# A change to a kernel

A Trainium2 kernel in raw Bass. Each change is traced through the code before it is run; then its result is given, and at the end why.

## The inputs

From the reference program:

~~~python
D_MODEL = 1024
BATCH = 1
SEQ = 512
DEPTH = 1
N_MEM = 256
HEAD_DIM = 64
ATTN_WIDTH = D_MODEL // 2
CONV_WIDTH = D_MODEL // 4
XATTN_WIDTH = D_MODEL // 4
N_ATTN_HEADS = ATTN_WIDTH // HEAD_DIM
N_XATTN_HEADS = 4
XATTN_HEAD_DIM = XATTN_WIDTH // N_XATTN_HEADS
MIX_WIDTH = ATTN_WIDTH + CONV_WIDTH + XATTN_WIDTH
IN_PROJ_WIDTH = 3 * ATTN_WIDTH + 3 * CONV_WIDTH + XATTN_WIDTH
DILATED_PATTERNS = ((128, 1), (512, 4), (2048, 16))
CONV_K = 3
D_FF = 4 * D_MODEL
ROPE_THETA = 10000.0
EPS = 1e-6
NEG_INF = -1e30
GRID_W = 64
CTX_LEN = 256
N_MOD = 6
MLA_V = 128
MLA_HEADS = D_MODEL // MLA_V
MLA_NOPE = 128
MLA_ROPE = 64
MLA_QK = MLA_NOPE + MLA_ROPE
MLA_Q_RANK = 3 * D_MODEL // 4
MLA_KV_RANK = D_MODEL // 4
MLA_WIDTH = MLA_HEADS * MLA_V
ROPE_BASE = 10000.0
Q_BLOCK = 128
HG_DK = 128
HG_HEADS = D_MODEL // HG_DK
HG_DV = D_MODEL // HG_HEADS
HG_FDIM = HG_HEADS * HG_DK
HG_WIDTH = HG_HEADS * HG_DV
HG_CHUNK = 64
N_EXPERTS = 32
TOP_K = 4
D_EXPERT = D_MODEL
def setup_inputs(seed=0):
    out = dict(first_inputs(seed))
    for name, value in second_inputs(seed + 1).items():
        if name != "x":
            out[name + "_2"] = value
    return out
def setup_inputs(seed=0):
    import zlib
    import numpy as np
    out = dict(_drawn_inputs(seed))
    spreads = {}
    factors = {'g_conv_out': 2.922,
     'g_xattn_out': 2.709,
     'ctx_2': 8.0,
     'c_ctx_2': 5.487,
     'b_mod_2': 4.014,
     'norm_mix_g_2': 8.0,
     'mla_q_norm_g_2': 8.0,
     'w_q_b_2': 5.348,
     'mla_kv_norm_g_2': 8.0,
     'hg_lb_logits_2': 8.0,
     'hg_norm_g_2': 8.0,
     'norm_ffn_g_2': 6.242,
     'b_router_2': 35.258,
     'b_gate_up_2': 55.432,
     'b_down_2': 200.0,
     'final_norm_g_2': 26.611}
    for name, (base, spread) in spreads.items():
        noise = np.random.default_rng([zlib.crc32(name.encode()), seed]).standard_normal(out[name].shape)
        drawn = base * np.exp(spread * noise) if base else spread * noise
        out[name] = jnp.asarray(drawn.astype(out[name].dtype))
    for name, factor in factors.items():
        out[name] = (out[name] * factor).astype(out[name].dtype)
    return out
~~~

## The kernel

This version passes the check below. Parts that the changes do not touch are left out, as marked.

~~~python
import numpy as np
import concourse.bass as bass
from concourse import mybir
from contextlib import ExitStack
P = 128
D = 1024
DC = D // P
T = 512
TT = T // P
M = 256
TA = T + M
AC = TA // P
DFF = 4096
HEADS1, DH1 = 8, 64
EPS = 1e-6
NEG = -1e30
SLOT = 2048
RING = 5
N_EXP, TOPK = 32, 4
N_BLOCKS = T * TOPK // P + N_EXP
N_ROWS = (N_BLOCKS + 1) * P
MT = 24
MC = 1024
LEVELS = 7
C_Q, C_KV, C_KR, C_HQ, C_ZF, C_ZB, C_V, C_G, C_P7, C_P8 = 0, 768, 1024, 1088, 2112, 3136, 4160, 5184, 6208, 7232
VECS = [("g_pre_mix", 8), ("g_mem", 8), ("conv_w", 6), ("g_attn_out", 4), ("g_conv_out", 2), ("g_xattn_out", 2),
# ... lines 27 to 29 left out
VEC_AT = {}
# ... lines 31 to 34 left out
N_VEC = _n
CONSTS = [("ident", P), ("ones", P), ("rot", P), ("band", T), ("levels", 15 * P // 4), ("reset", TA),
          ("inv_freq", 1), ("rot_sign", 1), ("axial_cos", T), ("axial_sin", T), ("tri", P), ("expert_no", N_EXP),
          ("block_no", N_BLOCKS), ("token_no", TT)]
CONST_AT = {}
# ... lines 40 to 43 left out
N_CONST = _n
def weight_tiles():
    out = []
    def cols(name, at, n, kc=DC, k0=0):
        out.append((name, k0, kc, [(at, n)], n))
# ... lines 49 to 75 left out
WT = weight_tiles()
NT = len(WT)
def build(nc, wt, xT, memT, ctxT, pos, vecs, consts, wr, br, wgu, bgu, wdn, bdn, out, hrows, tokof, yrows, blk_dram, dbg=None, stop=None):
    fp32, i32, u8 = mybir.dt.float32, mybir.dt.int32, mybir.dt.uint8
    ALU, ACT, AX = mybir.AluOpType, mybir.ActivationFunctionType, mybir.AxisListType
    F = ACT
    ctx = ExitStack()
    with ctx:
        def sb(name, cols, dt=fp32):
            return ctx.enter_context(nc.sbuf_tensor(name, [P, cols], dt))
        def sem(name):
            return ctx.enter_context(nc.semaphore(name))
        def v3(ap, n):
            return ap.rearrange("p (a b) -> p a b", a=n)
# ... lines 90 to 100 left out
        arena = sb("arena", 32000)
        G = ctx.enter_context(nc.psum_tensor("product_banks", [P, 2048], fp32))
        jb = [G[:, 512 * i:512 * i + 512] for i in range(4)]
        S = ctx.enter_context(nc.psum_tensor("score_banks", [P, 1024], fp32))
        PT = ctx.enter_context(nc.psum_tensor("turn_bank", [P, 512], fp32))
        PO = ctx.enter_context(nc.psum_tensor("out_bank", [P, 512], fp32))
        LB = [S[:, 0:512], S[:, 512:1024]]
        def const(name):
            k = dict(CONSTS)[name]
            return cst[:, CONST_AT[name]:CONST_AT[name] + k]
        def vcol(name, i=0, n=1):
            return vec[:, VEC_AT[name] + i:VEC_AT[name] + i + n]
# ... lines 113 to 115 left out
            def __init__(self, at=0):
                self.at = at
            def take(self, cols, n=None):
                a = arena[:, self.at:self.at + cols]
                self.at += cols
                assert self.at <= 32000, self.at
                return v3(a, n) if n else a
        A = Area()
# ... lines 124 to 141 left out
        A = Area(mark_h)
        mix_out = A.take(DC * T, DC)
        ffn = A.take(DFF // P * T, DFF // P)
        A = Area()
# ... lines 146 to 149 left out
        A = Area(mark2)
# ... lines 151 to 159 left out
        A = Area(mark2)
# ... lines 161 to 168 left out
        cum = A.take(2 * TA, 2)
        qq = A.take(T)
        dlt = A.take(2 * TA, 2)
        E = A.take(2 * TA, 2)
        X = A.take(2 * T, 2)
# ... lines 174 to 179 left out
        A = Area(mark2)
        mout2 = A.take(DC * T, DC)
        mw = arena[:, 0:MT * MC].rearrange("p (a b) -> p a b", a=MT)
        A = Area(MT * MC)
# ... lines 184 to 246 left out
        s_vec = sem("vector_step")
# ... lines 248 to 261 left out
        s_ec = sem("decay_exps")
# ... lines 263 to 267 left out
        s_d = sem("level_difference")
        s_e = sem("level_exps")
        s_x = sem("level_operand")
# ... lines 271 to 313 left out
        def tile_ap(t):
            _, _, kc, _, n = WT[t]
            s = t % RING
            return v3(ring[:, s * SLOT:s * SLOT + kc * n], kc)
# ... lines 318 to 320 left out
        def next_tile():
            state["tile"] += 1
            return state["tile"] - 1
        def pair(stage, groups, evacs):
            pairs.append((groups, evacs))
            stages.setdefault(stage, [len(pairs) - 1, len(pairs)])[1] = len(pairs)
# ... lines 327 to 340 left out
        def token_pair(stage, t, src, tiles, wcols, n, dst):
            groups, evacs = [], []
            for i, j in enumerate(tiles):
                w = tile_ap(t)
                mm = [(t, src[:, k, P * j:P * j + P], wcols(w, k)) for k in range(WT[t][2])]
                groups.append([(mm, P, 0, n)])
                evacs.append((dst[i], F.Copy, 1.0, 0.0, P, n))
            pair(stage, groups, evacs)
# ... lines 349 to 401 left out
        def head_part(t, part, src, width):
            w = tile_ap(t)
            return [([(t, w[:, k, P * part:P * part + P], src[:, k, 0:width]) for k in range(DC)], P, 0, width)]
        def head_values(t, tiles):
            w = tile_ap(t)
            return [([(t, ha[:, k, P * j:P * j + P], w[:, k, 0:P]) for k in range(DC)], P, P * i, P) for i, j in enumerate(tiles)]
# ... lines 408 to 410 left out
            def to(dst, func=F.Copy, cols=T):
                return (dst, func, 1.0, 0.0, P, cols)
# ... lines 413 to 428 left out
        def products_in(n):
            return sum(len(mm) for parts in pairs[n][0] for mm, _, _, _ in parts)
        def filled(stage, weights, i):
            a, b = stages[stage]
            total = sum(products_in(n) for n in range(a, b))
            done = total * sum(weights[:i + 1]) // sum(weights)
            n, left = a, done
            while n < b and products_in(n) <= left:
                left -= products_in(n)
                n += 1
            return done, n
        UNIT8, UNIT16, UNIT32 = [1] * 8, [1] * 16, [1] * 32
        HEAD_SLOTS = [18, 4, 13, 2] + [2] * 14 + [5]
        NORMS = [("pre_mix", x, 8, T), ("mem", mem, 8, M), ("attn", yatt, 4, T), ("conv", yconv, 2, T),
                 ("xattn", yxa, 2, T), ("post_mix", mix_out, 8, T), ("pre_mlp", x, 8, T), ("post_mlp", mix_out, 8, T),
                 ("mix2", x, 8, T), ("ctx", cx, 8, M), ("qin", qin, 6, T), ("ckv_lat", ckv, 2, T),
                 ("ckv_ctx", ckv[:, :, T:TA], 2, M)]
        NORMS += [(f"head{n}", osb.unsqueeze(1), 1, T) for n in range(8)]
        NORMS += [("ffn2", x, 8, T), ("final", x, 8, T)]
        NI = {n[0]: i for i, n in enumerate(NORMS)}
        chunk0 = [sum(n[2] for n in NORMS[:i]) for i in range(len(NORMS))]
        UNITS = []
# ... lines 451 to 458 left out
        U_X = len(UNITS)
# ... lines 460 to 465 left out
        U_M = len(UNITS)
# ... lines 467 to 479 left out
        ROPES = [(q1[:, c, :], cosT, sinT, P) for c in range(4)] + [(k1[:, c, :], cosT, sinT, P) for c in range(4)]
# ... lines 481 to 484 left out
        level_half = [P >> (i + 1) for i in range(LEVELS)]
        SEQ = [[4, 5, 0, 1, 2, 3], [5, 4, 3, 2, 1, 0]]
        tab_i = tab.bitcast(i32)
        desti_u = desti.bitcast(mybir.dt.uint32)
        NORM_FINAL = 13
        block = ctx.enter_context(nc.Block())
        @block.sync
        def _(sp):
# ... lines 493 to 501 left out
            if dbg is None:
# ... lines 503 to 510 left out
                def load_expert(e, b):
# ... lines 512 to 515 left out
                    for t in range(MT):
                        if b is not None:
                            sp.wait_ge(s_used, b * MT + (t + 1 - MT))
                        if t < 16:
                            k, hf = t % 8, t // 8
                            src = wgu[bass.ds(e, 1), P * k:P * k + P, MC * hf:MC * hf + MC]
                        else:
                            k = t - 16
                            src = wdn[bass.ds(e, 1), P * k:P * k + P, :]
                        sp.dma_start(mw[:, t, :], src.rearrange("a p n -> (a p) n")).then_inc(s_w[t], 16)
                load_expert(sp.value_load(tab_i[0:1, 0:1], min_val=0, max_val=N_EXP - 1), None)
                with sp.Fori(1, nb) as b:
                    load_expert(sp.value_load(tab_i[0:1, bass.ds(b, 1)], min_val=0, max_val=N_EXP - 1), b)
                sp.wait_ge(s_norm, NORM_FINAL)
                sp.dma_start(out, fin).then_inc(s_end, 16)
                sp.wait_ge(s_end, 16)
            if dbg is not None:
                sp.wait_ge(s_hg if stop == "hg" else s_res, 1 if stop == "x1" else 8 if stop == "hg" else 2)
                src = x if stop != "hg" else ymla
                sp.dma_start(dbg, src).then_inc(s_end, 16)
                sp.wait_ge(s_end, 16)
        @block.gpsimd
        def _(gp):
            gp.dma_start(ang.bitcast(i32), pos.partition_broadcast(P)).then_inc(s_pos, 16)
            gp.dma_start(mem, memT).then_inc(s_tok, 16)
            gp.memset(zeros, 0.0).then_inc(s_zero, 1)
            gp.wait_ge(s_zero, 1)
            gp.dma_start(tokof.rearrange("(p n) o -> p (n o)", p=P),
                         zeros.bitcast(i32)[:, 0:N_ROWS // P]).then_inc(s_yclear, 16)
            gp.wait_ge(s_res, 1)
            gp.dma_start(cx, ctxT).then_inc(s_tok, 16)
            if dbg is not None:
                return
            gp.wait_ge(s_hg, 8)
            gp.wait_ge(s_yclear, 16)
            gp.wait_ge(s_dest, 1)
            for i in range(TT):
                for k in range(TOPK):
                    j = TOPK * i + k
                    gp.indirect_dma_start(tokof, bass.IndirectOffsetOnAxis(desti_u[:, j:j + 1], 0),
                                          tokno.bitcast(i32)[:, i:i + 1], None).then_inc(s_scat, 16)
            gp.wait_ge(s_scat, 16 * TT * TOPK)
            gp.wait_ge(s_hst, 16 * TT)
            gp.wait_ge(s_tab, 1)
            nb = gp.value_load(tab_i[0:1, N_BLOCKS:N_BLOCKS + 1], min_val=T * TOPK // P, max_val=N_BLOCKS)
            gp.memset(held[0:1, :], 0.0).then_inc(s_held, 1)
            def hold_waits(n):
                gp.wait_ge(s_held, n)
                gp.tensor_tensor(held[0:1, :], zeros[0:1, 0:1], zeros[0:1, 0:1], ALU.add).then_inc(s_held, 1)
            def gather(row, count, holds=None):
                gp.dma_start(idx_in.bitcast(i32), tokof[bass.ds(row, P), :]).then_inc(s_tk, 16)
                gp.wait_ge(s_tk, count)
                if holds is not None:
                    hold_waits(holds)
                gp.indirect_dma_start(xg, None, hrows, bass.IndirectOffsetOnAxis(idx_in.bitcast(mybir.dt.uint32), 0)).then_inc(s_ga, 16)
            gather(0, 16)
            with gp.Fori(0, nb) as b:
                gp.wait_ge(s_brow, b * 32 + 32)
                gp.wait_ge(s_y, b + 1)
# ... lines 575 to 578 left out
                gather(b * P + P, b * 16 + 32, b * 2 + 2)
            gp.wait_ge(s_yst, nb * 16 + 32)
            for i in range(TT):
                for k in range(TOPK):
                    j = TOPK * i + k
                    if j == 0:
                        gp.wait_ge(s_used, nb * MT)
                        hold_waits(nb * 2 + 1)
                    if j >= 2:
                        gp.wait_ge(s_acc, j - 1)
# ... lines 589 to 591 left out
        def _(pe):
# ... lines 593 to 611 left out
            def products(stage):
                for _ in product_steps(stage):
                    pass
            class Filler:
                def __init__(self, stage, weights):
                    self.steps, self.stage, self.weights, self.done = product_steps(stage), stage, weights, 0
                def fill(self, i):
                    upto, _ = filled(self.stage, self.weights, i)
                    while self.done < upto:
                        next(self.steps)
                        self.done += 1
                    if i == len(self.weights) - 1:
                        next(self.steps, None)
            def norm(name):
                n = NI[name]
                _, _, nch, w = NORMS[n]
                for c in range(nch):
                    g = chunk0[n] + c
                    pe.wait_ge(s_sq, g + 1)
                    nc.tensor.matmul(PT[:, 0:w], ones, sq[:, g % 2, 0:w], start=(c == 0), stop=(c == nch - 1)).then_inc(s_mm, 1)
            def rope(r):
                buf, _, _, rows = ROPES[r]
                if r >= 2:
                    pe.wait_ge(s_rope, r - 1)
                pe.wait_ge(s_rot_in, 1)
                nc.tensor.matmul(LB[r % 2][0:rows, :], rot[0:rows, 0:rows], buf, start=True, stop=True).then_inc(s_rot, 1)
            def scores(u):
                U = UNITS[u]
                if u:
                    pe.wait_ge(s_exp, u)
                for grp in U["sc"]:
                    for i, (l, r, a, b) in enumerate(grp):
                        ins = nc.tensor.matmul(S[:, a:b], l, r, start=(i == 0), stop=(i == len(grp) - 1))
                ins.then_inc(s_sc, 1)
            def values(u):
                U = UNITS[u]
# ... lines 648 to 664 left out
            def attention(a, b, filler=None):
                scores(a)
                for u in range(a, b):
                    if u + 1 < b:
                        scores(u + 1)
                    if filler:
                        filler.fill(u - a)
                    values(u)
# ... lines 673 to 701 left out
            products("down")
            norm("post_mlp")
            if stop == "x1":
                return
            norm("mix2")
            norm("ctx")
            pe.wait_ge(s_norm, 8)
            products("in2")
            norm("qin")
            norm("ckv_lat")
            norm("ckv_ctx")
            pe.wait_ge(s_evac, stages["in2"][1])
            rope(8)
            pe.wait_ge(s_norm, 11)
            products("mla0")
            for g in range(4):
# ... lines 718 to 720 left out
                pe.wait_ge(s_rope, 11 + 2 * g)
                attention(U_M + 8 * g, U_M + 8 * g + 8, Filler(f"mla{g + 1}", UNIT8) if g < 3 else None)
            products("hg0")
            for n in range(8):
                m = n % 2
                filler = Filler(f"hg{n + 1}", HEAD_SLOTS) if n < 7 else None
                def fill(i):
                    if filler:
                        filler.fill(i)
                pe.wait_ge(s_evac, stages[f"hg{n}"][1])
                for d in range(2):
                    fill(2 * d)
                    if d == 0 and n:
                        norm(f"head{n - 1}")
                    pe.wait_ge(s_kd, 2 * n + d + 1)
                    for c in range(AC):
                        ins = nc.tensor.transpose(S[:, P * c:P * c + P], E[:, d, P * c:P * c + P], ident)
                    ins.then_inc(s_kt, 1)
                    fill(2 * d + 1)
                    pe.wait_ge(s_ktc, 2 * n + d + 1)
                    for j in range(5):
                        c = SEQ[d][j]
                        dst = PT[:, P * j:P * j + P] if j < 4 else LB[1][:, 256:384]
                        ins = nc.tensor.matmul(dst, kT[:, c, :], hv[:, c, P * m:P * m + P], start=True, stop=True)
                    ins.then_inc(s_ds, 1)
                    pe.wait_ge(s_st, 2 * n + d + 1)
                for L in range(15):
                    l = 15 * n + L
                    pe.wait_ge(s_x, l + 1)
                    if l >= 2:
                        pe.wait_ge(s_at, l - 1)
                    for c in range(TT):
                        cs_ = slice(P * c, P * c + P)
                        to = LB[L % 2][:, cs_]
                        if L < 14:
                            ins = nc.tensor.matmul(to, X[:, L % 2, cs_], X[:, L % 2, cs_], start=True, stop=True)
                        else:
                            nc.tensor.matmul(to, kk[:, 0, cs_], qq[:, cs_], start=True, stop=False)
                            ins = nc.tensor.matmul(to, kk[:, 1, cs_], qq[:, cs_], start=False, stop=True)
                    ins.then_inc(s_p, 1)
                    if L < 14:
                        fill(4 + L)
                pe.wait_ge(s_at, 15 * n + 15)
                for c in range(TT):
                    cs_ = slice(P * c, P * c + P)
                    nc.tensor.matmul(PO[:, cs_], St[:, 1 + c, :], qe[:, 0, cs_], start=True, stop=False)
                    nc.tensor.matmul(PO[:, cs_], St[:, 5 + 1 + (3 - c), :], qe[:, 1, cs_], start=False, stop=False)
                    ins = nc.tensor.matmul(PO[:, cs_], hv[:, c, P * m:P * m + P], At[:, cs_], start=False, stop=True)
                ins.then_inc(s_o, 1)
                fill(18)
            norm("head7")
            pe.wait_ge(s_hg, 8)
            products("out2")
            if dbg is not None:
                return
            norm("ffn2")
            pe.wait_ge(s_norm, 12)
            pe.wait_ge(s_route_w, 32)
            for i in range(TT):
                ts = slice(P * i, P * i + P)
# ... lines 781 to 799 left out
            pe.wait_ge(s_tab, 1)
            nb = pe.value_load(tab_i[0:1, N_BLOCKS:N_BLOCKS + 1], min_val=T * TOPK // P, max_val=N_BLOCKS)
            def turn(src, dst, signal):
                for c in range(4):
                    ins = nc.tensor.transpose(dst[:, P * c:P * c + P], src[:, P * c:P * c + P], ident)
                ins.then_inc(signal, 1)
# ... lines 806 to 809 left out
            with pe.Fori(0, nb) as b:
# ... lines 811 to 822 left out
                for k in range(DC):
# ... lines 824 to 838 left out
                    ins.then_inc(s_used, 1)
            pe.wait_ge(s_y, nb + 1)
            for i in range(TT):
                pe.wait_ge(s_acc, TOPK * i + TOPK)
# ... lines 843 to 849 left out
        def _(act):
            steps = [0]
            def link(ins):
                steps[0] += 1
                ins.then_inc(s_act, 1)
                act.wait_ge(s_act, steps[0])
            copied = [0]
            def evacuate(stage):
                evacuate_to(stages[stage][1])
            def evacuate_to(b):
                a, copied[0] = copied[0], b
                for n in range(a, b):
                    act.wait_ge(s_pair, n + 1)
                    for m, (dst, func, scale, bias, rows, cols) in enumerate(pairs[n][1]):
                        src = jb[2 * (n % 2) + m][0:rows, 0:cols]
                        if len(dst.shape) == 3:
                            src = v3(src, dst.shape[1])
                        ins = nc.scalar.activation(dst, src, func, bias=bias, scale=scale)
                    ins.then_inc(s_evac, 1)
            def norm_root(name):
                n = NI[name]
                w = NORMS[n][3]
                act.wait_ge(s_ms, n + 1)
                nc.scalar.activation(ms[:, 0:w], ms[:, 0:w], F.Sqrt).then_inc(s_rt, 1)
            def exps(u):
                U = UNITS[u]
                act.wait_ge(s_max, u + 1)
                src = masked[:, 0:U["nk"]] if U["mask"] is not None else S[:, 0:U["nk"]]
                scale = 1.0 if U["mask"] is not None else U["scale"]
                nc.scalar.activation(U["pr"][:, u % 2, 0:U["nk"]], src, F.Exp, bias=small[:, u % 2:u % 2 + 1], scale=scale,
                                     accum_out=small[:, 2 + u % 2:3 + u % 2]).then_inc(s_exp, 1)
            def attention(a, b, stage=None, weights=None):
                exps(a)
                for u in range(a, b):
                    U = UNITS[u]
# ... lines 885 to 887 left out
                    for g in range((nv + 3) // 4):
                        w = P * min(4, nv - 4 * g)
                        act.wait_ge(s_tr, turns0[u] + g + 1)
                        nc.scalar.activation(U["pt"][:, 512 * g:512 * g + w], PT[:, 0:w], F.Copy).then_inc(s_trc, 1)
                    if u + 1 < b:
                        exps(u + 1)
                    act.wait_ge(s_pv, u + 1)
                    nc.scalar.activation(U["dst"], PO[U["rows"], 0:P], F.Copy).then_inc(s_out, 1)
            act.wait_ge(s_zero, 1)
            for half in range(2):
                act.dma_start(yrows[:, 512 * half:512 * half + 512].rearrange("(p b) n -> p b n", p=P),
                              zeros.unsqueeze(1).broadcast_to([P, N_ROWS // P, 512])).then_inc(s_yst, 16)
            norm_root("pre_mix")
            norm_root("mem")
            act.wait_ge(s_ang, 1)
            nc.scalar.activation(sinT, trn, F.Sin).then_inc(s_sin, 1)
            act.wait_ge(s_ang, 2)
            nc.scalar.activation(cosT, ang, F.Sin).then_inc(s_sin, 1)
            act.wait_ge(s_silc, 1)
            nc.scalar.activation(small[:, 16:32], vcol("c_2", 0, 16), F.Sigmoid).then_inc(s_silc, 1)
            evacuate("in1")
# ... lines 909 to 916 left out
            evacuate("down")
            norm_root("post_mlp")
            if stop == "x1":
                return
            norm_root("mix2")
            norm_root("ctx")
            evacuate("in2")
            for n in ("qin", "ckv_lat", "ckv_ctx"):
                norm_root(n)
            evacuate("mla0")
            for g in range(4):
                attention(U_M + 8 * g, U_M + 8 * g + 8, f"mla{g + 1}" if g < 3 else None, UNIT8)
            act.wait_ge(s_lb, 1)
            nc.scalar.activation(small[:, 96:128], small[:, 96:128], F.Exp).then_inc(s_lbe, 1)
            evacuate("hg0")
            for n in range(8):
                m = n % 2
                def drain(i):
                    if n < 7:
                        if i == 0 and n:
                            act.wait_ge(s_hg, n)
                        evacuate_to(filled(f"hg{n + 1}", HEAD_SLOTS, i)[1])
                link(nc.scalar.activation(E[:, 0, 0:T], hq[:, m, :], F.Sigmoid))
                nc.scalar.activation(E[:, 1, 0:T], hg[:, m, :], F.Sigmoid).then_inc(s_sil, 1)
                for d in range(2):
                    act.wait_ge(s_f, 2 * n + d + 1)
                    link(nc.scalar.activation(lnA, lnA, F.Ln))
                    z = zs[:, 2 * d + m, :]
                    nc.scalar.activation(z, z, F.Ln).then_inc(s_ln, 1)
                    act.wait_ge(s_cum, 2 * n + d + 1)
                    link(nc.scalar.activation(E[:, d, :], dlt[:, d, :], F.Exp, scale=-1.0))
                    link(nc.scalar.activation(X[:, d, :], cum[:, d, 0:T], F.Exp))
                    ends = v3(cum[:, d, :], AC)[:, :, P - 1 if d == 0 else 0]
                    nc.scalar.activation(el[:, d, :], ends, F.Exp).then_inc(s_ec, 1)
                    if d == 0 and n:
                        norm_root(f"head{n - 1}")
                    drain(2 * d)
                    act.wait_ge(s_kt, 2 * n + d + 1)
                    nc.scalar.activation(kT.rearrange("p a b -> p (a b)"), S[:, 0:TA], F.Copy).then_inc(s_ktc, 1)
                    drain(2 * d + 1)
                for L in range(14):
                    l = 14 * n + L
                    act.wait_ge(s_d, l + 1)
                    hf = level_half[L % LEVELS]
                    fwd = L < LEVELS
                    dv = dlt[:, L % 2, 0:T].rearrange("p (b s) -> p b s", s=2 * hf)
                    ev = E[:, L % 2, 0:T].rearrange("p (b s) -> p b s", s=2 * hf)
                    up, lo = slice(hf, 2 * hf), slice(0, hf)
                    qh, kh = (up, lo) if fwd else (lo, up)
                    link(nc.scalar.activation(ev[:, :, qh], dv[:, :, qh], F.Exp))
                    nc.scalar.activation(ev[:, :, kh], dv[:, :, kh], F.Exp, scale=-1.0).then_inc(s_e, 1)
                    if L:
                        drain(3 + L)
                drain(17)
                act.wait_ge(s_o, n + 1)
                nc.scalar.activation(osb, PO[:, :], F.Copy).then_inc(s_osb, 1)
                drain(18)
            norm_root("head7")
            evacuate("out2")
            if dbg is not None:
                return
            norm_root("ffn2")
            act.wait_ge(s_top, 1)
            for i in range(TT):
                ins = nc.scalar.activation(prob[:, 4 * i:4 * i + 4], top8[:, i, 0:4], F.Exp, bias=small[:, 144 + i:145 + i],
                                           accum_out=small[:, 148 + i:149 + i])
            ins.then_inc(s_tope, 1)
            for i in range(TT):
                act.wait_ge(s_hT, i + 1)
                nc.scalar.activation(hr[:, i, :], S[:, :], F.Copy).then_inc(s_hc, 1)
            act.wait_ge(s_tab, 1)
            nb = act.value_load(tab_i[0:1, N_BLOCKS:N_BLOCKS + 1], min_val=T * TOPK // P, max_val=N_BLOCKS)
            def copy_turned(n, src, at, signal_in, signal, dst):
                act.wait_ge(signal_in, n)
                d = dst.rearrange("p a b -> p (a b)")[:, 512 * at:512 * at + 512]
                nc.scalar.activation(d, src[:, :], F.Copy).then_inc(signal, 1)
            copy_turned(1, PT, 0, s_xtp, s_xtc, xTb)
            copy_turned(2, PT, 1, s_xtp, s_xtc, xTb)
            with act.Fori(0, nb) as b:
                act.wait_ge(s_glu, b * 2 + 1)
                nc.scalar.activation(sig, glu, F.Sigmoid, scale=1.702).then_inc(s_sig, 1)
                copy_turned(b * 2 + 1, PT, 0, s_atp, s_atc, aT)
                act.wait_ge(s_glu, b * 2 + 2)
                nc.scalar.activation(sig, glu, F.Sigmoid, scale=1.702).then_inc(s_sig, 1)
                copy_turned(b * 2 + 2, PO, 1, s_atp, s_atc, aT)
                copy_turned(b * 2 + 3, PT, 0, s_xtp, s_xtc, xTb)
                copy_turned(b * 2 + 4, PT, 1, s_xtp, s_xtc, xTb)
                act.wait_ge(s_y, b + 2)
                act.dma_start(yrows[bass.ds(b * P, P), :], yb).then_inc(s_yst, 16)
            for i in range(TT):
                act.wait_ge(s_tT, i + 1)
                nc.scalar.activation(yT[:, :, P * i:P * i + P], v3(S[:, :], DC), F.Copy).then_inc(s_tTc, 1)
            norm_root("final")
        @block.vector
        def _(dve):
            steps = [0]
            V = nc.vector
            def link(ins):
                steps[0] += 1
                ins.then_inc(s_vec, 1)
                dve.wait_ge(s_vec, steps[0])
            def norm_stats(name, dim=None):
                n = NI[name]
                _, src, nch, w = NORMS[n]
                for c in range(nch):
                    g = chunk0[n] + c
                    if g >= 2:
                        dve.wait_ge(s_mm, g - 1)
                    V.tensor_tensor(sq[:, g % 2, 0:w], src[:, c, 0:w], src[:, c, 0:w], ALU.mult).then_inc(s_sq, 1)
                dve.wait_ge(s_mm, chunk0[n] + nch)
                V.tensor_scalar(ms[:, 0:w], PT[:, 0:w], 1.0 / (P * nch), EPS, ALU.mult, ALU.add).then_inc(s_ms, 1)
                dve.wait_ge(s_rt, n + 1)
                link(V.reciprocal(rstd[:, 0:w], ms[:, 0:w]))
            def norm_apply(name, dst, gain):
                _, src, nch, w = NORMS[NI[name]]
                for c in range(nch):
                    ins = V.scalar_tensor_tensor(dst[:, c, 0:w], src[:, c, 0:w], gain(c), rstd[:, 0:w], ALU.mult, ALU.mult)
                ins.then_inc(s_norm, 1)
            def norm(name, dst, vname):
                norm_stats(name)
                norm_apply(name, dst, lambda c: vcol(vname, c))
            def rope(r):
                buf, co, si, rows = ROPES[r]
                dve.wait_ge(s_rot, r + 1)
                if r:
                    dve.wait_ge(s_rope, r)
                t = tmp2 if r >= 8 else ang
                link(V.tensor_tensor(t[0:rows, :], LB[r % 2][0:rows, :], si, ALU.mult))
                link(V.tensor_tensor(buf, buf, co, ALU.mult))
                V.tensor_tensor(buf, buf, t[0:rows, :], ALU.add).then_inc(s_rope, 1)
            def maxes(u):
                U = UNITS[u]
                dve.wait_ge(s_sc, u + 1)
                nk = U["nk"]
                nm = small[:, u % 2:u % 2 + 1]
                if U["mask"] is not None:
                    link(V.scalar_tensor_tensor(masked[:, 0:nk], S[:, 0:nk], U["scale"], U["mask"], ALU.mult, ALU.add))
                    link(V.tensor_reduce(nm, masked[:, 0:nk], AX.X, ALU.max))
                    V.tensor_scalar(nm, nm, -1.0, None, ALU.mult).then_inc(s_max, 1)
                else:
                    link(V.tensor_reduce(nm, S[:, 0:nk], AX.X, ALU.max))
                    V.tensor_scalar(nm, nm, -U["scale"], None, ALU.mult).then_inc(s_max, 1)
            def attention(a, b):
                maxes(a)
                for u in range(a, b):
                    U = UNITS[u]
                    dve.wait_ge(s_exp, u + 1)
                    link(V.reciprocal(small[:, 4:5], small[:, 2 + u % 2:3 + u % 2]))
                    pr = U["pr"][:, u % 2, 0:U["nk"]]
                    V.tensor_scalar(pr, pr, small[:, 4:5], None, ALU.mult).then_inc(s_prob, 1)
                    if u + 1 < b:
                        maxes(u + 1)
# ... lines 1069 to 1083 left out
            PI = 3.1415925
# ... lines 1085 to 1116 left out
            def add_normed(name, gain):
                norm_stats(name)
                _, src, nch, w = NORMS[NI[name]]
                for c in range(nch):
                    link(V.scalar_tensor_tensor(src[:, c, :], src[:, c, :], gain(c), rstd[:, :], ALU.mult, ALU.mult))
                    link(V.tensor_tensor(x[:, c, :], x[:, c, :], src[:, c, :], ALU.add))
# ... lines 1123 to 1136 left out
            def modulated(name, dst, j, shift, who):
                norm_stats(name)
                _, src, nch, w = NORMS[NI[name]]
                for c in range(nch):
                    link(V.scalar_tensor_tensor(dst[:, c, 0:w], src[:, c, 0:w], gm[:, j, c:c + 1], rstd[:, 0:w], ALU.mult, ALU.mult))
                    ins = V.tensor_scalar(dst[:, c, 0:w], dst[:, c, 0:w], modv[:, 8 * shift + c, who:who + 1], None, ALU.add)
                    if c < nch - 1:
                        link(ins)
                ins.then_inc(s_norm, 1)
# ... lines 1146 to 1163 left out
            link(V.tensor_tensor(lbe[:, :, 0, :], lbv[:, :, 0, :], lb, ALU.subtract))
            V.tensor_tensor(lbe[:, :, 1, :], lbv[:, :, 1, :], lb, ALU.subtract).then_inc(s_lb, 1)
            dve.wait_ge(s_lbe, 1)
            link(V.tensor_tensor(olb, lbe[:, :, 0, :], lbe[:, :, 1, :], ALU.add))
            link(V.reciprocal(olb, olb))
            link(V.tensor_tensor(lb, lbe[:, :, 0, :], olb, ALU.mult))
            link(V.tensor_scalar(olb, lb, -1.0, 1.0, ALU.mult, ALU.add))
            def merge(n):
                m = n % 2
                dve.wait_ge(s_osb, n + 1)
                norm_stats(f"head{n}")
                link(V.scalar_tensor_tensor(osb, osb, vcol("hg_norm_g_2"), rstd[:, :], ALU.mult, ALU.mult))
                link(V.tensor_tensor(osb, osb, hg[:, m, :], ALU.mult))
                link(V.tensor_tensor(osb, osb, s8[:, m, :], ALU.mult))
                link(V.tensor_tensor(ymla[:, n, :], ymla[:, n, :], s7[:, m, :], ALU.mult))
                V.tensor_tensor(ymla[:, n, :], ymla[:, n, :], osb, ALU.add).then_inc(s_hg, 1)
            for n in range(8):
# ... lines 1181 to 1185 left out
                    for d in range(2):
# ... lines 1187 to 1192 left out
                        link(V.tensor_tensor(z, z, lnA, ALU.add))
                        cd = cum[:, d, :]
                        if d == 0:
                            link(V.tensor_tensor_scan(cd, const("reset"), z, 0.0, ALU.mult, ALU.add))
                        else:
                            link(V.tensor_tensor_scan(cd[:, ::-1], const("reset"), z[:, ::-1], 0.0, ALU.mult, ALU.add))
                        c3 = v3(cd, AC)
                        far = c3[:, :, P - 1:P] if d == 0 else c3[:, :, 0:1]
                        V.tensor_tensor(v3(dlt[:, d, :], AC), c3, far.broadcast_to([P, AC, P]), ALU.subtract).then_inc(s_cum, 1)
                        dve.wait_ge(s_ec, 2 * n + d + 1)
                        link(V.tensor_tensor(qe[:, d, :], qq, X[:, d, :], ALU.mult))
                        V.tensor_tensor(E[:, d, :], E[:, d, :], kk[:, d, :], ALU.mult).then_inc(s_kd, 1)
                        if d == 0 and n:
                            merge(n - 1)
                        dve.wait_ge(s_ds, 2 * n + d + 1)
                        link(V.tensor_copy(St[:, 5 * d, :], PT[:, 0:P]))
                        for j in range(1, 5):
                            src = PT[:, P * j:P * j + P] if j < 4 else LB[1][:, 256:384]
                            c = SEQ[d][j]
                            ins = V.scalar_tensor_tensor(St[:, 5 * d + j, :], St[:, 5 * d + j - 1, :], el[:, d, c:c + 1], src,
                                                         ALU.mult, ALU.add)
                            if j < 4:
                                link(ins)
                        ins.then_inc(s_st, 1)
                    def views(a, hf):
                        return a.rearrange("p (b s) -> p b s", s=2 * hf)
                    def difference(L):
                        hf, d = level_half[L % LEVELS], L // LEVELS
                        c3 = views(cum[:, d, 0:T], hf)
                        ref = c3[:, :, hf - 1:hf] if d == 0 else c3[:, :, hf:hf + 1]
                        nb = T // (2 * hf)
                        V.tensor_tensor(views(dlt[:, L % 2, 0:T], hf), c3, ref.broadcast_to([P, nb, 2 * hf]),
                                        ALU.subtract).then_inc(s_d, 1)
                    def gather(L):
                        dve.wait_ge(s_p, 15 * n + L + 1)
                        if 15 * n + L:
                            dve.wait_ge(s_at, 15 * n + L)
                        mk = level_masks[:, L:L + 1, :].broadcast_to([P, TT, P])
                        V.copy_predicated(v3(At, TT), mk, v3(LB[L % 2], TT)).then_inc(s_at, 1)
                    difference(0)
                    for L in range(14):
                        if L < 13:
                            if L >= 1:
                                pass
                            difference(L + 1)
                        dve.wait_ge(s_e, 14 * n + L + 1)
                        hf, d = level_half[L % LEVELS], L // LEVELS
                        up, lo = slice(hf, 2 * hf), slice(0, hf)
                        qh, kh = (up, lo) if d == 0 else (lo, up)
                        ev, xv = views(E[:, L % 2, 0:T], hf), views(X[:, L % 2, :], hf)
                        link(V.tensor_tensor(xv[:, :, qh], ev[:, :, qh], views(qq, hf)[:, :, qh], ALU.mult))
                        V.tensor_tensor(xv[:, :, kh], ev[:, :, kh], views(kk[:, d, 0:T], hf)[:, :, kh], ALU.mult).then_inc(s_x, 1)
                        if L >= 1:
                            gather(L - 1)
                    V.memset(small[:, 8:9], 0.0).then_inc(s_x, 1)
                    gather(13)
                    gather(14)
            merge(7)
            dve.wait_ge(s_evac, stages["out2"][1])
            for c in range(DC):
                ins = V.scalar_tensor_tensor(x[:, c, :], mout2[:, c, :], modv[:, 16 + c, 0:1], x[:, c, :], ALU.mult, ALU.add)
                if c < DC - 1:
                    link(ins)
            ins.then_inc(s_res, 1)
            if dbg is not None:
                return
            dve.wait_ge(s_res, 2)
# ... lines 1260 to 1267 left out
            hot3 = hot.rearrange("p (a e) -> p a e", e=N_EXP)
            en = const("expert_no").unsqueeze(1).broadcast_to([P, 16, N_EXP])
            i3 = idxf.rearrange("p a b -> p (a b)").unsqueeze(2).broadcast_to([P, 16, N_EXP])
            link(V.tensor_tensor(hot3, en, i3, ALU.is_equal))
            V.tensor_reduce(member, hot.rearrange("p (i k e) -> p i e k", i=TT, k=TOPK), AX.X, ALU.add).then_inc(s_mem, 1)
# ... lines 1273 to 1279 left out
            link(V.tensor_tensor_scan(block_end, ones[:, 0:N_EXP], blocks_of, 0.0, ALU.mult, ALU.add))
            link(V.tensor_tensor(first_row, block_end, blocks_of, ALU.subtract))
            link(V.tensor_scalar(first_row, first_row, float(P), None, ALU.mult))
            link(V.tensor_tensor(rank, v3(PO[:, 128:128 + TT * N_EXP], TT), first_row.unsqueeze(1).broadcast_to([P, TT, N_EXP]), ALU.add))
            for i in range(TT):
                a = hot2.rearrange("p (i k e) -> p i k e", i=TT, k=TOPK)[:, i]
# ... lines 1286 to 1298 left out
            LOOP_STEPS = 5
# ... lines 1300 to 1302 left out
                def step(ins):
                    done[0] += 1
                    ins.then_inc(s_vl, 1)
                    dve.wait_ge(s_vl, b * LOOP_STEPS + done[0])
# ... lines 1307 to 1339 left out
def constants():
    c = np.zeros((P, N_CONST), np.float32)
    def put(name, a):
        c[:, CONST_AT[name]:CONST_AT[name] + dict(CONSTS)[name]] = a
# ... lines 1344 to 1357 left out
        hf = P >> (i + 1)
# ... lines 1359 to 1366 left out
    put("inv_freq", np.tile(inv.astype(np.float32), 4)[:, None])
    row, col = np.repeat(np.arange(T // 64), 64).astype(np.float32), np.tile(np.arange(64), T // 64).astype(np.float32)
    ax = np.float32(10000.0) ** (-np.arange(16, dtype=np.float32) / np.float32(16))
    a = np.concatenate([row[:, None] * ax, col[:, None] * ax], axis=1).T
    put("axial_cos", np.tile(np.cos(a), (4, 1)))
    put("axial_sin", np.tile(np.sin(a), (4, 1)))
# ... lines 1373 to 1378 left out
    def fm(a):
        a = np.asarray(a)
        return np.ascontiguousarray(a.T.reshape(-1, P, a.shape[0]).transpose(1, 0, 2))
# ... lines 1382 to 1401 left out
ORDER = ["wt", "xT", "memT", "ctxT", "pos", "vecs", "consts", "wr", "br", "wgu", "bgu", "wdn", "bdn"]
DEBUG = None
def kernel(**inputs):
# ... lines 1405 to 1408 left out
    args = [nc.dram_tensor(f"in_{k}", arrays[f"in_{k}"].shape, mybir.dt.from_np(arrays[f"in_{k}"].dtype),
                           kind="ExternalInput").ap() for k in ORDER]
    f32, i32 = mybir.dt.float32, mybir.dt.int32
    out = nc.dram_tensor("outT", (P, DC, T), f32, kind="ExternalOutput").ap()
    hrows = nc.dram_tensor("h_rows", (T, D), f32).ap()
    tokof = nc.dram_tensor("token_of_row", (N_ROWS, 1), i32).ap()
    yrows = nc.dram_tensor("y_rows", (N_ROWS, D), f32).ap()
    blk = nc.dram_tensor("block_table", (1, 64), i32).ap()
# ... lines 1417 to 1424 left out
~~~

## The check

Each version is built for the chip and then run in the instruction-level simulator with its race detector on. The run must end, and the outputs must be finite and agree with the reference within bounds. A version can fail by a data race, a semaphore race, a deadlock, NaN or inf, wrong values, a read of memory that it has not written, or a refusal by the build. The simulator fills memory that was never written with NaN and refuses most reads of bytes that still belong to an earlier tile.

## Change 1, to the kernel above

~~~diff
--- before.py
+++ after.py
@@ -438,7 +438,7 @@
                 n += 1
             return done, n
         UNIT8, UNIT16, UNIT32 = [1] * 8, [1] * 16, [1] * 32
-        HEAD_SLOTS = [18, 4, 13, 2] + [2] * 14 + [5]
+        HEAD_SLOTS = [7, 1, 5, 1] + [1] * 14 + [2]
         NORMS = [("pre_mix", x, 8, T), ("mem", mem, 8, M), ("attn", yatt, 4, T), ("conv", yconv, 2, T),
                  ("xattn", yxa, 2, T), ("post_mix", mix_out, 8, T), ("pre_mlp", x, 8, T), ("post_mlp", mix_out, 8, T),
                  ("mix2", x, 8, T), ("ctx", cx, 8, M), ("qin", qin, 6, T), ("ckv_lat", ckv, 2, T),
@@ -544,6 +544,17 @@
                          zeros.bitcast(i32)[:, 0:N_ROWS // P]).then_inc(s_yclear, 16)
             gp.wait_ge(s_res, 1)
             gp.dma_start(cx, ctxT).then_inc(s_tok, 16)
+            for n in range(8):
+                gp.wait_ge(s_ec, 2 * n + 2)
+                for L in range(14):
+                    hf, d = level_half[L % LEVELS], L // LEVELS
+                    nb = T // (2 * hf)
+                    if L >= 2:
+                        gp.wait_ge(s_e, 14 * n + L - 1)
+                    c3 = cum[:, d, 0:T].rearrange("p (b s) -> p b s", s=2 * hf)
+                    ref = c3[:, :, hf - 1:hf] if d == 0 else c3[:, :, hf:hf + 1]
+                    gp.tensor_tensor(dlt[:, L % 2, 0:T].rearrange("p (b s) -> p b s", s=2 * hf), c3,
+                                     ref.broadcast_to([P, nb, 2 * hf]), ALU.subtract).then_inc(s_d, 1)
             if dbg is not None:
                 return
             gp.wait_ge(s_hg, 8)
@@ -730,8 +741,6 @@
                 pe.wait_ge(s_evac, stages[f"hg{n}"][1])
                 for d in range(2):
                     fill(2 * d)
-                    if d == 0 and n:
-                        norm(f"head{n - 1}")
                     pe.wait_ge(s_kd, 2 * n + d + 1)
                     for c in range(AC):
                         ins = nc.tensor.transpose(S[:, P * c:P * c + P], E[:, d, P * c:P * c + P], ident)
@@ -768,7 +777,7 @@
                     ins = nc.tensor.matmul(PO[:, cs_], hv[:, c, P * m:P * m + P], At[:, cs_], start=False, stop=True)
                 ins.then_inc(s_o, 1)
                 fill(18)
-            norm("head7")
+                norm(f"head{n}")
             pe.wait_ge(s_hg, 8)
             products("out2")
             if dbg is not None:
@@ -948,8 +957,6 @@
                     link(nc.scalar.activation(X[:, d, :], cum[:, d, 0:T], F.Exp))
                     ends = v3(cum[:, d, :], AC)[:, :, P - 1 if d == 0 else 0]
                     nc.scalar.activation(el[:, d, :], ends, F.Exp).then_inc(s_ec, 1)
-                    if d == 0 and n:
-                        norm_root(f"head{n - 1}")
                     drain(2 * d)
                     act.wait_ge(s_kt, 2 * n + d + 1)
                     nc.scalar.activation(kT.rearrange("p a b -> p (a b)"), S[:, 0:TA], F.Copy).then_inc(s_ktc, 1)
@@ -957,6 +964,8 @@
                 for L in range(14):
                     l = 14 * n + L
                     act.wait_ge(s_d, l + 1)
+                    if L >= 2:
+                        act.wait_ge(s_x, 15 * n + L - 1)
                     hf = level_half[L % LEVELS]
                     fwd = L < LEVELS
                     dv = dlt[:, L % 2, 0:T].rearrange("p (b s) -> p b s", s=2 * hf)
@@ -971,7 +980,7 @@
                 act.wait_ge(s_o, n + 1)
                 nc.scalar.activation(osb, PO[:, :], F.Copy).then_inc(s_osb, 1)
                 drain(18)
-            norm_root("head7")
+                norm_root(f"head{n}")
             evacuate("out2")
             if dbg is not None:
                 return
@@ -1202,8 +1211,6 @@
                         dve.wait_ge(s_ec, 2 * n + d + 1)
                         link(V.tensor_tensor(qe[:, d, :], qq, X[:, d, :], ALU.mult))
                         V.tensor_tensor(E[:, d, :], E[:, d, :], kk[:, d, :], ALU.mult).then_inc(s_kd, 1)
-                        if d == 0 and n:
-                            merge(n - 1)
                         dve.wait_ge(s_ds, 2 * n + d + 1)
                         link(V.tensor_copy(St[:, 5 * d, :], PT[:, 0:P]))
                         for j in range(1, 5):
@@ -1216,25 +1223,13 @@
                         ins.then_inc(s_st, 1)
                     def views(a, hf):
                         return a.rearrange("p (b s) -> p b s", s=2 * hf)
-                    def difference(L):
-                        hf, d = level_half[L % LEVELS], L // LEVELS
-                        c3 = views(cum[:, d, 0:T], hf)
-                        ref = c3[:, :, hf - 1:hf] if d == 0 else c3[:, :, hf:hf + 1]
-                        nb = T // (2 * hf)
-                        V.tensor_tensor(views(dlt[:, L % 2, 0:T], hf), c3, ref.broadcast_to([P, nb, 2 * hf]),
-                                        ALU.subtract).then_inc(s_d, 1)
                     def gather(L):
                         dve.wait_ge(s_p, 15 * n + L + 1)
                         if 15 * n + L:
                             dve.wait_ge(s_at, 15 * n + L)
                         mk = level_masks[:, L:L + 1, :].broadcast_to([P, TT, P])
                         V.copy_predicated(v3(At, TT), mk, v3(LB[L % 2], TT)).then_inc(s_at, 1)
-                    difference(0)
                     for L in range(14):
-                        if L < 13:
-                            if L >= 1:
-                                pass
-                            difference(L + 1)
                         dve.wait_ge(s_e, 14 * n + L + 1)
                         hf, d = level_half[L % LEVELS], L // LEVELS
                         up, lo = slice(hf, 2 * hf), slice(0, hf)
@@ -1247,7 +1242,7 @@
                     V.memset(small[:, 8:9], 0.0).then_inc(s_x, 1)
                     gather(13)
                     gather(14)
-            merge(7)
+                    merge(n)
             dve.wait_ge(s_evac, stages["out2"][1])
             for c in range(DC):
                 ins = V.scalar_tensor_tensor(x[:, c, :], mout2[:, c, :], modv[:, 16 + c, 0:1], x[:, c, :], ALU.mult, ALU.add)
~~~

### Trace

1. The hunks in order.
 - `HEAD_SLOTS` keeps 19 entries; its sum goes from 70 to 30.
 - gpsimd gains 8 x 14 `tensor_tensor` subtracts, `cum` -> `dlt[:, L % 2, 0:T]`. It waits on `s_ec` and `s_e` and increments `s_d`.
 - PE: `norm(head n-1)` leaves the d = 0 step, and `norm(f"head{n}")` follows `fill(18)` (PT, `s_sq`, `s_mm`).
 - ACT: `norm_root` moves likewise; the level loop gains `act.wait_ge(s_x, 15 * n + L - 1)`.
 - DVE: `merge(n - 1)` leaves d = 0 and `merge(n)` ends the head; `difference` disappears.

2. `HEAD_SLOTS`. Indices 0 to 18 are used: `fill(2 * d)`, `fill(2 * d + 1)`, `fill(4 + L)` up to 17, then 18. The list has 4 + 14 + 1 = 19 entries. At i = 18, `filled` gives total * 30 // 30, so every product is issued, and `next(self.steps, None)` finishes the generator. At i = 0 the share is 7/30 against 18/70, nearly equal. Whether PE can stall inside a fill is taken up in step 8.

3. gpsimd legality and names. Operands are SBUF fp32; no PSUM is involved. The argument order matches `hold_waits`. The views are those of the removed `difference`: for L = 0, hf = 64, `c3` is [P, 4, 128] and `ref` is [P, 4, 1] broadcast; for L = 6, hf = 1 and the shape is [P, 256, 2]. The Python `nb` is rebound later by `value_load` before its use there. Each core works on its own 16 partitions, so no gpsimd instruction needs another core's preceding output.

4. Does gpsimd read `cum` only after it is written? DVE links both scans, then increments `s_cum`; ACT waits `s_cum` at 2n + d + 1 and later increments `s_ec`. gpsimd waits `s_ec` >= 2n + 2, so both directions are done: 2 for head 0, 8 for head 3, 16 for head 7. The old contents of `dlt[:, d]` were read by `link(nc.scalar.activation(E[:, d, :], dlt[:, d, :], ...))`, and that link completes before the `s_ec` increment. L = 0 and L = 1 may therefore overwrite both slots.

5. Slot reuse in `dlt`. For L = 2, gpsimd waits `s_e` >= 14n + 1, which level 0 sets after ACT's two exps (the first linked, the second carrying the increment). For L = 13 the value is 14n + 12, which is level 11's. ACT reads level L after `s_d` >= 14n + L + 1; gpsimd is now the sole incrementer, so the total is 112 and the count is exact. Could DVE write the next head's `cum` or `dlt` while gpsimd is still at work? DVE's last level waits `s_e` >= 14n + 14; ACT reached that through `s_d` >= 14n + 14. Both the gpsimd accesses and the ACT reads precede it.

6. Removing `difference` also removed an order. Formerly `s_d` for level L told ACT that DVE had finished multiplying level L - 2 out of `E[:, L % 2]`. Is that restored? Each head adds 14 increments plus the memset's one to `s_x`, so 15. Level L - 2 brings it to 15n + L - 1, which is exactly the new wait: L = 2 of head 0 waits 1; L = 13 of head 7 waits 117, level 11's increment. The first product is linked, so both reads are done. Levels 0 and 1 have no such wait. There `E` holds the product with `kk`, read by PE transposes, and ACT has already waited `s_kt` for d = 0 and d = 1. Across heads, ACT has waited `s_o`, behind PE's `s_at` >= 15n + 15, hence behind all DVE products. The gap is covered.

7. Other reuse in the level loop. `X[:, L % 2]` is rewritten at iteration L only after `gather(L - 2)` in iteration L - 1 waited on `s_p` for that level. `difference` supplied none of this. `LB` reuse is held by `pe.wait_ge(s_at, l - 1)`.

8. Deadlock trial with PE, ACT, DVE and gpsimd.
 - fill(0) may need drain(0), which waits `s_hg` >= n; `merge(n - 1)` now runs before DVE enters head n, and PE's norm for it comes before fill(0).
 - fill(1) follows the `s_kt` increment, so ACT copies `kT` and enters drain(1).
 - fill(2) follows `s_st`, so DVE is free to serve d = 1 and ACT reaches drain(2). fill(3) follows the second `s_kt`.
 - fill(4 + L) needs at most drain(4 + L), which follows ACT level L + 1. That level now needs `s_x` of level L - 1, which lies behind `gather(L - 3)`, whose matmul PE has already issued. A middle trip, L = 6: fill(10) needs at most ACT level 7, DVE level 5 and PE level 3, all earlier.
 - fill(17) needs at most drain(17), after ACT level 13, on DVE level 11 and PE level 9.
 - gpsimd level L needs only ACT level L - 2. No cycle appears. The body of `product_steps` is left out.

9. Head end. PE increments `s_o`, runs fill(18), then waits `s_sq`. ACT copies PO to `osb`, runs drain(18), then waits `s_ms`. DVE finishes `gather(14)`, waits `s_osb` >= n + 1 and squares. ACT's increment of `s_osb` comes before drain(18), and PE's pairs come before its norm, so all three advance. `chunk0` order is unchanged: head0 to head7 still sit between `ckv_ctx` and `ffn2`, so `s_mm`, `s_sq`, `s_ms` and `s_rt` keep their counts. Head 7 takes the same route without a filler.

10. PT. Does the norm matmul hit a PT region still being read? DVE's `St` reads ended at `s_st` >= 2n + 2, which PE waited for. Does the next head's `s_ds` matmul overwrite PT before `ms` is formed? PE first waits `s_kd` of the next head, issued after `merge(n)`, which waited `s_rt` behind the PT read. On bank access the Trainium skill's PSUM page says that two engines in one bank and quadrant collide; these are ordered apart.

11. `merge(n)` operands `hg[:, m]`, `s8[:, m]`, `s7[:, m]` hold head n. Evacuations during head n target index (n + 1) % 2; those for head n + 2 begin after `act.wait_ge(s_hg, n + 1)`, set by `merge(n)`. `osb` is rewritten by ACT after the next `s_o`, well beyond that wait, or in head 7, whose drains have no such wait, beyond the `s_cum` wait, which DVE raises after `merge(6)`. `ymla[:, n, :]` is head n's slice. DVE lines 1181 to 1185 and 1187 to 1192 are left out, but their index is the next head's.

12. After the loop, `out2` evacuates over the area at `mark2`, where `cum` and `dlt` may lie. PE waits `s_hg` >= 8; behind it stand DVE's `s_e` >= 112, ACT's `s_d` >= 112 and gpsimd's last access. That chain orders the new engine too.

13. Weighing. No fault was met. The riskiest new access is ACT's rewrite of `E[:, L % 2]` without the old DVE-issued `s_d`; `act.wait_ge(s_x, 15 * n + L - 1)` closes it with the right count. Next is gpsimd's write of `dlt`, closed by the `s_ec` and `s_e` waits. The arithmetic is the same subtraction. The forecast is a pass, with some doubt left for unprinted lines.

Verdict before the run: it passes the check (chance of passing: 88 in 100).

### Result

The version passed the check.

## Why change 1 passed

A near version failed with a data race:

~~~text
RaceCondition: Single-core race (core 0)
READ(arena) without proper synchronization with prior op WRITE(arena) which is Activation instruction #482, but this READ is only synchronized with Activation instructions through #479.
Prior Instruction I-7274 : ACT Activation wait:S[level_difference]>=3 out=[dt.float32@arena_set+24848:[[32000, 128], [32, 16], [1, 16]]] in=[dt.float32@arena_set+23312:[[32000, 128], [32, 16], [1, 16]], 0, 1, 0] func=ActivationFunctionType.Exp  update:S[scalar_step]++1
[cut]
~~~

From that version to this one (the hunks that bear on the fault; 7 others are left out):

~~~diff
--- before.py
+++ after.py
@@ -969,4 +965,6 @@
                     l = 14 * n + L
                     act.wait_ge(s_d, l + 1)
+                    if L >= 2:
+                        act.wait_ge(s_x, 15 * n + L - 1)
                     hf = level_half[L % LEVELS]
                     fwd = L < LEVELS
~~~

It could most easily have broken at the rewrite of `E[:, L % 2, 0:T]`. In the old code DVE issued `difference(L)` after the products of level L - 2, so the `s_d` count ACT waited for also stood behind those reads. Moving the subtraction to gpsimd breaks that link: before raising `s_d` in the level loop gpsimd waits only for `s_ec` and `s_e`, which ACT itself raises. The new line `act.wait_ge(s_x, 15 * n + L - 1)` restores it: each head adds 14 + 1 increments, and level L - 2 brings `s_x` to exactly 15n + L - 1.

The near version lacks that wait. Its named writer waits for `S[level_difference]>=3`, which is head 0, L = 2. The step 32 and run 16 in its pattern match `level_half[2]` = 16, and the output lies 1536 columns past the input, as `E` lies past `dlt`. Two exps per level make #482 the first of level 2 and, if `drain(4)` evacuates nothing between them, #479 the last of level 0. The unnamed reader is therefore likely a DVE product of level 0, `ev[:, :, qh]` or `ev[:, :, kh]`, reading slot 0.

The rule comes from the code and the message: an engine that overwrites what another engine reads must wait on the reader's signal, or on one that stands behind it. The moved `merge` and norms also hold, since PE, ACT and DVE move them together and the norm order stays.

The trace in hindsight. The forecast was right. Step 6 decided it: it saw that removing `difference` removed an order and matched the new wait by count (1 for head 0, L = 2; 117 for head 7, L = 13). Step 8 rested partly on the left-out `product_steps`, step 11 on left-out evacuation targets and DVE lines, and step 12 on a guess where `cum` and `dlt` lie. The pass settles those doubts for the simulator's schedule and race detector; a chip was not run.

To carry over. When a producer moves to another engine, list what its semaphore also implied about earlier reads on the old engine, and check by count that a new wait covers each buffer slot the consumer rewrites.
